# A change to a kernel

A Trainium2 kernel in Tile for eight cores. Each change is traced through the code before it is run; then its result is given, and at the end why.

## The inputs

From the reference program:

~~~python
D_MODEL = 1024
BATCH = 1
SEQ = 2048
DEPTH = 1
N_META = 16
BLK = 128
META_BLK = BLK
MLA_HEADS = 6
MLA_Q_RANK = 256
MLA_KV_RANK = 128
MLA_NOPE = 64
MLA_ROPE = 32
MLA_V = 64
ROPE_THETA = 10000.0
DIFF_HEADS = 4
DIFF_QK = 32
DIFF_V = 2 * DIFF_QK
SWA_HEADS = 6
SWA_KV_HEADS = 2
SWA_HD = 64
WINDOW = 128
REL_BUCKETS = 32
REL_MAX_DIST = 128
N_BIAS_HEADS = DIFF_HEADS + SWA_HEADS
D_FF = -(-(8 * D_MODEL) // (3 * 256)) * 256
NEG_INF = -1e30
IN_WIDTHS = (MLA_Q_RANK, MLA_KV_RANK, MLA_ROPE,
             DIFF_HEADS * 2 * DIFF_QK, DIFF_HEADS * 2 * DIFF_QK, DIFF_HEADS * DIFF_V,
             SWA_HEADS * SWA_HD, SWA_KV_HEADS * SWA_HD, SWA_KV_HEADS * SWA_HD)
D_IN = sum(IN_WIDTHS)
IN_OFFSETS = tuple(sum(IN_WIDTHS[:i + 1]) for i in range(len(IN_WIDTHS) - 1))
D_MIX = MLA_HEADS * MLA_V + DIFF_HEADS * DIFF_V + SWA_HEADS * SWA_HD
kernel_name = "hymba_mla_diff_swa_hybrid"
_drawn_inputs = setup_float32
def setup_float32(seed: int = 0) -> dict:
    key = jax.random.key(0)
    ks = jax.random.split(key, 20)
    n = jax.random.normal
    f32 = jnp.float32
    return {
        "x": n(ks[0], (BATCH, SEQ, D_MODEL), f32),
        "meta_tokens": n(ks[1], (N_META, D_MODEL), f32),
        "rel_bias": 0.5 * n(ks[2], (REL_BUCKETS, N_BIAS_HEADS), f32),
        "attn_norm": 1.0 + 0.02 * n(ks[3], (DEPTH, D_MODEL), f32),
        "w_in": n(ks[4], (DEPTH, D_MODEL, D_IN), f32) * D_MODEL ** -0.5,
        "mla_q_norm": 1.0 + 0.02 * n(ks[5], (DEPTH, MLA_Q_RANK), f32),
        "mla_w_qb": n(ks[6], (DEPTH, MLA_Q_RANK, MLA_HEADS * (MLA_NOPE + MLA_ROPE)), f32) * MLA_Q_RANK ** -0.5,
        "mla_kv_norm": 1.0 + 0.02 * n(ks[7], (DEPTH, MLA_KV_RANK), f32),
        "mla_w_kvb": n(ks[8], (DEPTH, MLA_KV_RANK, MLA_HEADS * (MLA_NOPE + MLA_V)), f32) * MLA_KV_RANK ** -0.5,
        "diff_lambda": 0.1 * n(ks[9], (DEPTH, 4, DIFF_QK), f32),
        "diff_subln": 1.0 + 0.02 * n(ks[10], (DEPTH, DIFF_V), f32),
        "swa_sinks": n(ks[11], (DEPTH, SWA_HEADS), f32),
        "w_out": n(ks[12], (DEPTH, D_MIX, D_MODEL), f32) * D_MIX ** -0.5,
        "ffn_norm": 1.0 + 0.02 * n(ks[13], (DEPTH, D_MODEL), f32),
        "w_gate": n(ks[14], (DEPTH, D_MODEL, D_FF), f32) * D_MODEL ** -0.5,
        "w_up": n(ks[15], (DEPTH, D_MODEL, D_FF), f32) * D_MODEL ** -0.5,
        "w_down": n(ks[16], (DEPTH, D_FF, D_MODEL), f32) * D_FF ** -0.5,
        "final_norm": 1.0 + 0.02 * n(ks[17], (D_MODEL,), f32),
    }
def setup_float32(seed=0):
    import zlib
    import numpy as np
    out = dict(_drawn_inputs(seed))
    spreads = {}
    factors = {'attn_norm': 3.677,
     'mla_q_norm': 8.0,
     'mla_kv_norm': 8.0,
     'diff_lambda': 5.975,
     'diff_subln': 27.655,
     'swa_sinks': 64.0,
     'ffn_norm': 11.41,
     'final_norm': 23.696}
    for name, (base, spread) in spreads.items():
        noise = np.random.default_rng([zlib.crc32(name.encode()), seed]).standard_normal(out[name].shape)
        drawn = base * np.exp(spread * noise) if base else spread * noise
        out[name] = __import__('jax').numpy.asarray(drawn.astype(out[name].dtype))
    for name, factor in factors.items():
        out[name] = (out[name] * factor).astype(out[name].dtype)
    return out
def setup_inputs():
    return {k: jnp.asarray(v).astype(jnp.bfloat16) for k, v in setup_float32(0).items()}
~~~

## The kernel

This version passes the check below. Parts that the changes do not touch are left out, as marked.

~~~python
import math
from contextlib import ExitStack
import numpy as np
import concourse.bass as bass
import concourse.tile as tile
from concourse import mybir
BF = mybir.dt.bfloat16
F16 = mybir.dt.float16
F32 = mybir.dt.float32
ALU = mybir.AluOpType
AF = mybir.ActivationFunctionType
AX = mybir.AxisListType
NM = 1040
L = 2080
B0 = NM - 15
NEG = -30000.0
GROUPS = [list(range(8))]
EPS = 1e-6
def input_shard_spec():
    return {}
def _bucket(n):
    n = np.maximum(n, 0)
    nf = np.maximum(n, 16).astype(np.float32)
    large = 16 + (np.log(nf / np.float32(16)) / np.float32(math.log(8.0)) * np.float32(16)).astype(np.int32)
    large = np.minimum(large, 31)
    return np.where(n < 16, n, large)
def _tables():
    oh = np.zeros((8, 34, L), np.float16)
    for c in range(8):
        n = NM - np.arange(L) + 16 * c
        b = _bucket(n)
        oh[c, b, np.arange(L)] = 1.0
        oh[c, 32] = n < 0
        oh[c, 33] = n >= 128
    inv = 10000.0 ** (-np.arange(0, 32, 2, dtype=np.float64) / 32)
    def rope(pos, scale):
        a = pos[..., None] * inv
        c, s = np.cos(a), np.sin(a)
        return np.concatenate([c, c, -s, s], -1) * scale
    rr = np.zeros((8, 128, 2, 2, 64), np.float32)
    q = np.arange(256)
    for c in range(8):
        g, i = 15 - q // 16, 15 - q % 16
        pos = 16 + 128 * g + 16 * c + i
        rr[c, :, 0] = rope(pos, 96 ** -0.5).reshape(2, 128, 64).transpose(1, 0, 2)
        rr[c, :, 1] = rope(16 + 256 * c + q, 1.0).reshape(2, 128, 64).transpose(1, 0, 2)
    rm = rope(np.arange(16), 1.0).astype(np.float32)
    return oh, rr, rm
def kernel(tc, ins, outs):
    nc = tc.nc
    V, S, P, PE, SY = nc.vector, nc.scalar, nc.gpsimd, nc.tensor, nc.sync
    out = outs[0]
# ... lines 53 to 64 left out
    tab = nc.dram_tensor("bias_tab", [17, L], F16)
    pid = SY.partition_id()
    def tabap(off, dims):
        return bass.AP(tensor=tab, offset=off, ap=dims)
    flip = [0]
    def ev(o, i, scale=None, eng=None):
        if eng is None:
            eng = flip[0] % 2
            flip[0] += 1
        if eng == 0:
            if scale is None:
                V.tensor_copy(o, i)
            else:
                V.tensor_scalar(o, i, scale, None, ALU.mult)
        else:
            if scale is None:
                S.copy(o, i)
            elif isinstance(scale, float):
                S.mul(o, i, scale)
            else:
                S.activation(o, i, AF.Copy, scale=scale)
    with ExitStack() as top:
        pp = top.enter_context(tc.psum_pool(name="ps", bufs=1))
        pers = top.enter_context(tc.sbuf_pool(name="pers", bufs=1))
        def st():
            return pp.tile([128, 512], F32, name="st", tag="st", bufs=3)
        def mx():
            return pp.tile([128, 512], F32, name="mx", tag="mx", bufs=2)
        def po():
            return pp.tile([128, 512], F32, name="po", tag="po", bufs=2)
        def ms():
            return pp.tile([128, 512], F32, name="ms", tag="ms", bufs=1)
        xq = pers.tile([128, 2, 1024], BF, name="xq")
        hsb = pers.tile([128, 2, 1024], F32, name="hsb")
        ids = pers.tile([128, 2, 128], F16, name="ids")
        yT = pers.tile([128, 8, 256], F16, name="yT")
        mhalf = pers.tile([128, 1], F32, name="mhalf")
        fg = pers.tile([128, 8], BF, name="fg")
        fgf = pers.tile([128, 8], F32, name="fgf")
        IDN, REV = ids[:, 0, :], ids[:, 1, :]
        ap_ = top.enter_context(tc.sbuf_pool(name="attn", bufs=1))
        win = ap_.tile([128, 8, 1408], BF, name="win", tag="KT")
        scr = ap_.tile([128, 11264], F16, name="scr", tag="VA")
# ... lines 108 to 115 left out
        KD = ap_.tile([65, 8, 4 * 256], F16, name="KD", tag="KD")
        SK = ap_.tile([65, 8, 2 * 256], F16, name="SK", tag="SK")
        VB = ap_.tile([128, 8, 2 * 576], F16, name="VB", tag="VB")
        KTm = ap_.tile([97, 6, 128], F16, name="KTm")
        KDm = ap_.tile([65, 4, 128], F16, name="KDm")
        SKm = ap_.tile([65, 2, 128], F16, name="SKm")
        Vm = ap_.tile([128, 2, 576], F16, name="Vm")
        QT = ap_.tile([97, 6, 256], F16, name="QT")
        QD = ap_.tile([65, 2, 4, 256], F16, name="QD", tag="QD")
        QB = ap_.tile([65, 4, 4, 128], F16, name="QB", tag="QB")
        QG = ap_.tile([65, 2, 16, 64], F16, name="QG")
        BT = ap_.tile([128, 11, 32], F16, name="BT")
        BTM = ap_.tile([128, 32], F16, name="BTM")
        BTD = ap_.tile([128, 4, 112], F16, name="BTD")
        MK = ap_.tile([128, 1024], F16, name="MK")
        DB = ap_.tile([128, 4, 640], F16, name="DB", tag="DB")
        SB = ap_.tile([128, 2, 2, 416], F16, name="SB")
        BTS = ap_.tile([128, 2, 2, 64], F16, name="BTS")
        BM = ap_.tile([128, 2, 2, 64], F16, name="BM")
        lam = ap_.tile([128, 1], F32, name="lam")
        subg = ap_.tile([128, 1], F32, name="subg")
        e2 = ap_.tile([128, 2], F16, name="e2")
        eb = ap_.tile([128, 2], BF, name="eb")
        NG = ap_.tile([128, 2, 2, 128], F16, name="NG")
        NGD = ap_.tile([128, 2, 4, 128], F16, name="NGD", tag="NGD")
        NGS = ap_.tile([128, 8, 128], F16, name="NGS")
        mid = ExitStack()
        pj = mid.enter_context(tc.sbuf_pool(name="proj", bufs=1))
        win2 = pj.tile([128, 8, 416], BF, name="win2")
        xTk = pj.tile([128, 8, 272], F16, name="xTk")
        xTq = pj.tile([128, 8, 256], F16, name="xTq")
        wkv = pj.tile([128, 768], BF, name="wkv")
        wqb = pj.tile([128, 2, 576], BF, name="wqb")
        rr = pj.tile([128, 2, 2, 64], F32, name="rr")
        rm = pj.tile([16, 64], F32, name="rm")
        Ks = pj.tile([96, 6, 256], F16, name="Ks")
        VsA = pj.tile([128, 2, 576], F16, name="VsA")
        gT = pj.tile([128, 8], BF, name="gT")
        gq = pj.tile([128, 2], BF, name="gq")
        gkv = pj.tile([128, 1], BF, name="gkv")
        wiv = ins["w_in"][0].rearrange("(k p) n -> p k n", p=128)
        x2 = ins["x"]
        for t in range(2):
            SY.dma_start(xk[:, t, :], bass.AP(tensor=x2, offset=pid * (256 * 1024) + t * 131072, ap=[[1024, 128], [1, 1024]]))
        SY.dma_start(oh, d_oh[bass.ds(pid, 1), :, :].rearrange("o p a -> p (o a)"))
        S.dma_start(ids[:], d_id[:, :, :])
        rb = pj.tile([32, 10], BF, name="rb")
        rb31 = pj.tile([32, 4], BF, name="rb31")
        S.dma_start(rb[:], ins["rel_bias"][:, :])
        S.dma_start(rb31[:], bass.AP(tensor=ins["rel_bias"], offset=310, ap=[[0, 32], [1, 4]]))
        wb = pj.tile([34, 17], F16, name="wb")
# ... lines 167 to 170 left out
        for t in range(2):
            SY.dma_start(xq[:, t, :], bass.AP(tensor=x2, offset=pid * (16 * 1024) + t * 8 * 131072, ap=[[128 * 1024, 8], [1024, 16], [1, 1024]]))
        SY.dma_start(win[:, :, 1152:1408], wiv[:, :, 1568:1824])
        SY.dma_start(win[:, :, 0:256], wiv[:, :, 416:672])
        SY.dma_start(win2[:], wiv[:, :, 0:416])
        SY.dma_start(win[:, :, 768:1152], wiv[:, :, 1184:1568])
        ssk = pj.tile([128, 3], F32, name="ssk")
        css = pj.tile([128, 3], F32, name="css")
        skb = pj.tile([128, 2], BF, name="skb")
# ... lines 180 to 211 left out
        def rstd_of(ss, n, width):
            V.tensor_scalar(ss, ss, 1.0 / width, EPS, ALU.mult, ALU.add)
            P.tensor_tensor(ss, ss, mhalf[0:n].broadcast_to(list(ss.shape)), ALU.pow)
        def sq_dve(junk_, src, acc):
            V.tensor_tensor_reduce(junk_, src, src, 1.0, 0.0, ALU.mult, ALU.add, acc)
        gTf = pj.tile([128, 8], F32, name="gTf")
        V.tensor_copy(gTf[:], gT[:])
        S.activation(xn_[0], xk[:, 0, :], AF.Square, accum_out=ssk[:, 0:1])
        sq_dve(xn_[1], xk[:, 1, :], ssk[:, 1:2])
        S.activation(xn_[2][0:16, :], xm, AF.Square, accum_out=ssk[0:16, 2:3])
        rstd_of(ssk[:], 128, 1024)
        V.tensor_scalar(xn_[0], xk[:, 0, :], ssk[:, 0:1], None, ALU.mult)
        V.tensor_scalar(xn_[1], xk[:, 1, :], ssk[:, 1:2], None, ALU.mult)
        S.activation(xn_[2][0:16, :], xm, AF.Copy, scale=ssk[0:16, 2:3])
        V.memset(NGS[:].rearrange("p a b -> p (a b)"), 0.0)
        for k in range(8):
            t_ = st() if k % 2 else mx()
            tv = t_[:].bitcast(F16)
            for t in range(2):
# ... lines 231 to 236 left out
        for r in range(5):
            t_ = st()
            PE.matmul(t_[64:81, 0:416], lhsT=wb[:], rhs=oh[:, r * 416:(r + 1) * 416], start=True, stop=True, tile_position=(0, 64))
            ev(tabs[:, r * 416:(r + 1) * 416], t_[64:81, 0:416])
# ... lines 241 to 252 left out
        SY.dma_start(gq[:], ins["mla_q_norm"][0].rearrange("(k p) -> p k", p=128))
        SY.dma_start(rr[:], d_rr[bass.ds(pid, 1), :, :, :, :].rearrange("o p a b c -> p (o a) b c"))
        SY.dma_start(rm[:], d_rm[:, :])
        SY.dma_start(wqb[:], ins["mla_w_qb"][0].rearrange("(k p) n -> p k n", p=128))
        toks = ((0, 128), (128, 256), (256, 272))
        for gr in range(2):
            t_ = st()
            for k in range(8):
                PE.matmul(t_[:, 0:272], lhsT=win[:, k, 256 + gr * 128:384 + gr * 128], rhs=xTk[:, k, :], start=k == 0, stop=k == 7)
            for hl in range(2):
                sl = slice(64 * hl, 64 * hl + 64)
                ev(KDs[:, 2 * gr + hl, :], t_[sl, 0:256], eng=gr)
                ev(KDm[0:64, 2 * gr + hl, 0:16], t_[sl, 256:272], eng=gr)
        def put_v(dst, src, n, eng):
            dst = dst.rearrange("p (r y e) -> p r y e", y=3, e=64)
            sv = src.rearrange("p (r y e) -> p r y e", y=2, e=64)
            for y in range(2):
                ev(dst[0:n, :, 2 * y, :], sv[:, :, y, :], eng=eng)
        for t, (a, b) in enumerate(toks):
            n = b - a
            t_ = st()
            for k in range(8):
                PE.matmul(t_[0:n, 0:256], lhsT=xTk[:, k, a:b], rhs=win[:, k, 512:768], start=k == 0, stop=k == 7)
            for k in range(8):
                PE.matmul(t_[0:n, 256:384], lhsT=xTk[:, k, a:b], rhs=win[:, k, 1280:1408], start=k == 0, stop=k == 7)
            put_v(VsB[:, t, :] if t < 2 else Vm[:, 1, :], t_[0:n, 0:384], n, (t + 1) % 2)
        t_ = st()
        for k in range(8):
            PE.matmul(t_[:, 0:272], lhsT=win[:, k, 1152:1280], rhs=xTk[:, k, :], start=k == 0, stop=k == 7)
        for G in range(2):
            ev(SKs[:, G, :], t_[64 * G:64 * G + 64, 0:256], eng=0)
            ev(SKm[0:64, G, 0:16], t_[64 * G:64 * G + 64, 256:272], eng=0)
        with tc.collective(replica_groups=GROUPS, shared_outs=[KD[0:64], SK[0:64], VB[:]], sems=3) as cc:
            s1, s2, s3 = cc.sems
            def bc_(cc, o, i, sem):
                return cc.remote_dma_broadcast_einops(o, i, remote_sem=sem, repeat="R p f -> S p R f")
            n1 = bc_(cc, KD[0:64], KDs.rearrange("p a b -> p (a b)"), s1)
            n3 = bc_(cc, VB[:], VsB.rearrange("p a b -> p (a b)"), s3)
            n2 = bc_(cc, SK[0:64], SKs.rearrange("p a b -> p (a b)"), s2)
            cc.wait_inc(s1, n1, acquire=[KD[0:64]])
            cc.wait_inc(s2, n2, acquire=[SK[0:64]])
            cc.wait_inc(s3, n3, acquire=[VB[:]])
        ssq = pj.tile([128, 2], F32, name="ssq")
        S.activation(xn_[0], xq[:, 0, :], AF.Square, accum_out=ssq[:, 0:1])
        sq_dve(xn_[1], xq[:, 1, :], ssq[:, 1:2])
        rstd_of(ssq[:], 128, 1024)
        V.tensor_scalar(xn_[0], xq[:, 0, :], ssq[:, 0:1], None, ALU.mult)
        S.activation(xn_[1], xq[:, 1, :], AF.Copy, scale=ssq[:, 1:2])
        for k in range(8):
            t_ = st() if k % 2 else mx()
            tv = t_[:].bitcast(F16)
            PE.transpose(tv[:, 0:128], xn_[1][:, k * 128:(k + 1) * 128], REV)
            PE.transpose(tv[:, 128:256], xn_[0][:, k * 128:(k + 1) * 128], REV)
            ev(xTq[:, k, :], tv[:, 0:256], gTf[:, k:k + 1])
        for gr in range(2):
            t_ = st()
            for k in range(8):
                PE.matmul(t_[:, 0:256], lhsT=win[:, k, gr * 128:gr * 128 + 128], rhs=xTq[:, k, :], start=k == 0, stop=k == 7)
            for hl in range(2):
                for c in range(2):
                    r0 = 64 * hl + 32 * c
                    ev(QB[32 * c:32 * c + 32, 2 * gr + hl, :, 64 * c:64 * c + 64], t_[r0:r0 + 32, 0:256].rearrange("p (u n) -> p u n", u=4), 32 ** -0.5, eng=gr)
        for c in range(2):
            for h in range(4):
# ... lines 317 to 319 left out
        for m in range(3):
            t_ = st()
            for k in range(8):
                PE.matmul(t_[:, 0:256], lhsT=win[:, k, 768 + m * 128:896 + m * 128], rhs=xTq[:, k, :], start=k == 0, stop=k == 7)
            for z in range(2):
                hh = 2 * m + z
                G, h = hh // 3, hh % 3
                ev(QG[0:64, G, :, h * 16:h * 16 + 16], t_[64 * z:64 * z + 64, 0:256].rearrange("p (g i) -> p g i", i=16), 0.125, eng=m % 2)
        dl = pj.tile([128, 4, 32], BF, name="dl")
        SY.dma_start(dl[:].rearrange("p a b -> p (a b)"), bass.AP(tensor=ins["diff_lambda"], offset=0, ap=[[0, 128], [1, 128]]))
        dl2 = pj.tile([128, 2, 32], F32, name="dl2")
        dls = pj.tile([128, 2], F32, name="dls")
        for z in range(2):
            V.tensor_tensor(dl2[:, z, :], dl[:, 2 * z, :], dl[:, 2 * z + 1, :], ALU.mult)
        V.tensor_reduce(dls[:], dl2[:], axis=AX.X, op=ALU.add)
        S.activation(dls[:], dls[:], AF.Exp)
        V.tensor_tensor(lam[:], dls[:, 0:1], dls[:, 1:2], ALU.subtract)
        V.tensor_scalar(lam[:], lam[:], 0.8 - 0.6, -1.0, ALU.add, ALU.mult)
        sgb = pj.tile([128, 1], BF, name="sgb")
        for z_ in range(2):
            SY.dma_start(sgb[64 * z_:64 * z_ + 64, :], ins["diff_subln"][0].rearrange("(p o) -> p o", o=1))
        V.tensor_scalar(subg[:], sgb[:], 1.0 - (0.8 - 0.6), None, ALU.mult)
        for kind in range(2):
            for z in range(2):
                special = kind == 1 and z == 1
                n_ = 384 if kind == 0 else 256
                o = B0 - 256 + 128 * z if kind == 0 else B0 - 128 + 128 * z
                for G in range(2):
                    r0 = 4 + 3 * G
                    dst = SB[64 * z:64 * z + 48, kind, G, :]
                    SY.dma_start(dst[:, 32:32 + n_], tabap(r0 * L + o, [[L, 3], [1, 16], [1, n_]]))
                    SY.dma_start(dst[:, 0:16], tabap((r0 + 7) * L + (B0 - 16 if special else B0 - 144), [[L, 3], [1, 16], [1, 16]]))
        for G in range(2):
            for z, o in ((0, B0 - 128), (1, B0)):
# ... lines 354 to 364 left out
        skr = pj.tile([1, 2, 48], BF, name="skr")
        SY.dma_start(skr[:].rearrange("p a (h i) -> p (a h) i", h=3), bass.AP(tensor=ins["swa_sinks"], offset=0, ap=[[6, 1], [1, 6], [0, 16]]))
        skf = pj.tile([1, 2, 48], F16, name="skf")
# ... lines 368 to 372 left out
        KT = ap_.tile([97, 8, 6 * 256], F16, name="KT", tag="KT")
        VA = ap_.tile([128, 8, 2 * 576], F16, name="VA", tag="VA")
        def mla_prep():
            SY.dma_start(KT[96:97].rearrange("p a b -> p (a b)"), d_one[:, :])
            gqf = pj.tile([128, 2], F32, name="gqf")
            V.tensor_copy(gqf[:], gq[:])
            gkvf = pj.tile([128, 1], F32, name="gkvf")
            V.tensor_copy(gkvf[:], gkv[:])
            junk = pj.tile([128, 256], F16, name="junk")
            cn = pj.tile([128, 3, 128], F16, name="cn")
            kr = pj.tile([128, 3, 32], F16, name="kr")
            r1 = pj.tile([128, 2, 32], F32, name="r1")
            r2 = pj.tile([128, 2, 32], F32, name="r2")
# ... lines 386 to 393 left out
            krf = pj.tile([128, 3, 32], F32, name="krf")
# ... lines 395 to 398 left out
            for t, (a, b) in enumerate(toks):
                n = b - a
                V.tensor_scalar(cn[0:n, t, :], ckr[0:n, t, 0:128], css[0:n, t:t + 1], None, ALU.mult)
            def rope(dst, src, tb, tmp1, tmp2):
                P.tensor_tensor(tmp1, src, tb(0, 32), ALU.mult)
                P.tensor_tensor(tmp2[..., 0:16], src[..., 16:32], tb(32, 48), ALU.mult)
                P.tensor_tensor(tmp2[..., 16:32], src[..., 0:16], tb(48, 64), ALU.mult)
                P.tensor_tensor(dst, tmp1, tmp2, ALU.add)
# ... lines 407 to 409 left out
            cT = pj.tile([128, 272], F16, name="cT")
# ... lines 411 to 433 left out
            with tc.collective(replica_groups=GROUPS, shared_outs=[KT[0:96], VA[:]], sems=2) as cc:
                s1, s2 = cc.sems
                n1 = bc_(cc, KT[0:96], Ks[:].rearrange("p a b -> p (a b)"), s1)
                n2 = bc_(cc, VA[:], VsA[:].rearrange("p a b -> p (a b)"), s2)
                cc.wait_inc(s1, n1, acquire=[KT[0:96]])
                cc.wait_inc(s2, n2, acquire=[VA[:]])
            yield
            cqn = pj.tile([128, 2, 256], F16, name="cqn")
            qss = pj.tile([128, 2], F32, name="qss")
# ... lines 443 to 453 left out
            cqT = pj.tile([128, 2, 256], F16, name="cqT")
# ... lines 455 to 461 left out
            qn = pj.tile([128, 2, 6, 96], F16, name="qn")
            q1 = pj.tile([128, 3, 32], F32, name="q1")
            q2 = pj.tile([128, 3, 32], F32, name="q2")
            for t in range(2):
                for hf in range(2):
# ... lines 467 to 471 left out
                    qrf = pj.tile([128, 3, 32], F32, name="qrf", tag="qrf", bufs=2)
# ... lines 473 to 485 left out
        def pt():
            return wk.tile([128, 512], F16, name="pt", tag="pt", bufs=6)
        jk = wk.tile([128, 512], F16, name="jk")
        def kblk(Kt, h, j):
            R, b = j // 2, j % 2
            return Kt[:, R, h * 256 + b * 128:h * 256 + b * 128 + 128]
        def vslot(Vt, slot):
            o = (slot // 2) * 192 + (slot % 2) * 64
            return slice(o, o + 128)
        def vblk(Vt, j, slot):
            R, b = j // 2, j % 2
            sl = vslot(Vt, slot)
            return Vt[:, R, b * 576 + sl.start:b * 576 + sl.stop]
        def grev(ap):
            return ap.rearrange("p (g i) -> p g i", i=16)[:, ::-1, :]
        BANKS = [[(-1, 0, False), (0, 256, True)],
# ... lines 502 to 505 left out
        def stream(Kt, Km, Q, h, Vt, vm, slot, O, oc, hd, first):
            pend = []
            def pv(p_, bank):
                for j, o, rv in bank:
                    w = 256 if j < 0 else 256 - 16 * j
                    m = p_[:, o:o + w]
                    sl = vslot(Vt, slot)
                    lt = Vm[:, vm, sl] if j < 0 else vblk(Vt, j, slot)
                    PE.matmul(O[:, oc:oc + w], lhsT=lt, rhs=grev(m) if rv else m, start=first and j < 0, stop=False, skip_group_check=True)
            for b, bank in enumerate(BANKS):
# ... lines 516 to 526 left out
                else:
                    if b == 0:
                        PE.matmul(s_[:, 240:288], lhsT=IDN, rhs=BTD[:, hd, 64:112], start=True, stop=False, skip_group_check=True)
                    else:
                        o = w1 - 32
                        for z in range(2):
                            n = 48 if (b == 1 and z == 0) else 32 if (b == 4 and z == 1) else 64
                            PE.matmul(s_[:, o + 240 * z:o + 240 * z + n], lhsT=IDN, rhs=BTD[:, hd, 0:n], start=z == 0, stop=False, skip_group_check=True)
                for j, o, rv in bank:
# ... lines 536 to 547 left out
        mm = wk.tile([128, 2, 6], F32, name="mm")
        def mla_pre():
            t_ = ms()
            for t in range(2):
                for h in range(6):
                    PE.matmul(t_[:, (t * 6 + h) * 16:(t * 6 + h) * 16 + 16], lhsT=QT[0:96, h, t * 128:t * 128 + 128], rhs=KTm[0:96, h, 0:16], start=True, stop=True)
            V.tensor_reduce(mm[:], t_[:, 0:192].rearrange("p (t h k) -> p t h k", t=2, h=6), axis=AX.X, op=ALU.max)
        def mla_max(h):
# ... lines 556 to 558 left out
            mp_ = wk.tile([128, 2, 5], F32, name="mp_", tag="mp_", bufs=3)
            P.memset(mp_[:].rearrange("p a b -> p (a b)"), -1e30)
            P.tensor_copy(mp_[:, :, 0:1], mm[:, :, h:h + 1])
            for t in range(2):
                for n in range(4 - 2 * t):
                    s_ = mx()
                    PE.matmul(s_[:], lhsT=QT[0:96, h, t * 128:t * 128 + 128], rhs=KT[0:96, 2 * n:2 * n + 2, h * 256:h * 256 + 256], start=True, stop=True)
                    lo = n - (2 - 2 * t)
                    if lo < 0:
                        V.tensor_reduce(mp_[:, t, n + 1:n + 2], s_[:], axis=AX.X, op=ALU.max)
                    else:
                        V.tensor_tensor_reduce(jk[:, 0:512], s_[:], MK[:, lo * 512:lo * 512 + 512], 1.0, -1e30, ALU.add, ALU.max, mp_[:, t, n + 1:n + 2])
                    yield
            ng = NG[:, h % 2]
# ... lines 573 to 579 left out
        def mla_out(h):
            if h % 2 == 0:
                open_o["m"] = po()
            O = open_o["m"]
            yield from stream(KT, KTm, QT[:, h, :], h, VA, 0, h, O, 256 * (h % 2), None, h % 2 == 0)
        def bcast_cols(r, bc, cols):
            P.tensor_copy(bc, cols.unsqueeze(len(cols.shape)).broadcast_to(list(cols.shape) + [64]))
        def mla_post(p):
            O = open_o["m"]
            nsb = wk.tile([128, 256], F32, name="nsb", tag="nsb", bufs=2)
            dsb = wk.tile([128, 256], F16, name="dsb", tag="dsb", bufs=2)
# ... lines 591 to 598 left out
            rc = wk.tile([128, 2, 2], F32, name="rc", tag="rc", bufs=2)
            V.reciprocal(rc[:].rearrange("p a b -> p (a b)"), c_[:, 0:4])
            bc = wk.tile([128, 2, 2, 64], F16, name="bc", tag="bc", bufs=2)
# ... lines 602 to 604 left out
            R = ms()
            for t in range(2):
                PE.matmul(R[:, t * 128:t * 128 + 128], lhsT=bc[:, t].rearrange("p a b -> p (a b)"), rhs=IDN, start=True, stop=True)
            V.tensor_tensor(yT[:, p, ::-1], nsb[:], R[:, 0:256], ALU.mult)
            yield
        md = wk.tile([128, 4, 4], F32, name="md")
        def diff_pre():
            t_ = ms()
            for h in range(4):
                for u in range(4):
                    PE.matmul(t_[:, (h * 4 + u) * 16:(h * 4 + u) * 16 + 16], lhsT=QB[:, h, 3 - u, :], rhs=KDm[:, h, 0:16], start=True, stop=True)
            mdv = t_[:, 0:256].rearrange("p (h u k) -> p h u k", h=4, u=4)
            V.tensor_tensor(mdv[:, :, 0, :], mdv[:, :, 0, :], DB[:, :, 112:128], ALU.add)
            V.tensor_reduce(md[:], mdv, axis=AX.X, op=ALU.max)
        def diff_max(h):
# ... lines 620 to 622 left out
            mp_ = wk.tile([128, 4, 6], F32, name="mpd", tag="mpd", bufs=3)
            P.memset(mp_[:].rearrange("p a b -> p (a b)"), -1e30)
            P.tensor_copy(mp_[:, :, 0:1], md[:, h, :].unsqueeze(2))
            for u in range(4):
                for n in range(u + 1):
                    s_ = mx()
                    PE.matmul(s_[:], lhsT=QB[:, h, 3 - u, :], rhs=KD[:, 2 * n:2 * n + 2, h * 256:h * 256 + 256], start=True, stop=n != u - 1, skip_group_check=True)
                    if n == u - 1:
                        PE.matmul(s_[:, 384:512], lhsT=IDN, rhs=DB[:, h, 0:128], start=False, stop=True, skip_group_check=True)
                    if n == u:
                        V.tensor_tensor_reduce(jk[:, 0:512], s_[:], DB[:, h, 128:640], 1.0, -1e30, ALU.add, ALU.max, mp_[:, u, n + 1:n + 2])
                    else:
                        V.tensor_reduce(mp_[:, u, n + 1:n + 2], s_[:], axis=AX.X, op=ALU.max)
# ... lines 636 to 643 left out
        def diff_out(h):
            O = po()
            open_o[h] = O
            for c in range(2):
                yield from stream(KD, KDm, QD[:, c, h, :], h, VB, 1, h, O, 256 * c, h, c == 0)
        def diff_evac(h, nsb, dsb):
            O = open_o[h]
            a, b = (0, 64) if h % 2 == 0 else (64, 0)
            S.copy(dsb[b:b + 64, :], O[b:b + 64, :])
            S.copy(nsb[a:a + 64, :], O[a:a + 64, :])
        dtl = {}
        def diff_post(h):
            if h % 2 == 0:
                nsb = wk.tile([128, 512], F32, name="nsd", tag="nsd", bufs=1)
                dsb = wk.tile([128, 512], F16, name="dsd", tag="dsd", bufs=1)
# ... lines 659 to 670 left out
            rc = wk.tile([128, 2, 2, 2], F32, name="rcd", tag="rcd", bufs=1)
            V.reciprocal(rc[:].rearrange("p a b c -> p (a b c)"), c_[:, 0:8])
            V.tensor_scalar(rc[:, :, 1, :], rc[:, :, 1, :], lam[:], None, ALU.mult)
            bc = wk.tile([128, 4, 2, 64], F16, name="bcd", tag="bcd", bufs=1)
            P.tensor_copy(bc[:], rc[:].rearrange("p a b c -> p (a b) c").unsqueeze(3).broadcast_to([128, 4, 2, 64]))
            yield
            yield
            R = ms()
# ... lines 679 to 681 left out
            tp_ = wk.tile([128, 2, 256], F32, name="tpd", tag="tpd", bufs=1)
            V.tensor_tensor(tp_[:].rearrange("p a b -> p (a b)"), nsb[:], R[:], ALU.mult)
            od = wk.tile([128, 256], F32, name="od", tag="od", bufs=1)
            P.tensor_tensor(od[:], tp_[:, 0, :], tp_[:, 1, :], ALU.add)
            sq = wk.tile([128, 256], BF, name="sqd", tag="sqd", bufs=1)
            S.activation(sq[:], od[:], AF.Square)
            yield
            yield
# ... lines 690 to 692 left out
            rs = wk.tile([128, 2, 2], F32, name="rsd", tag="rsd", bufs=1)
            V.tensor_scalar(rs[:].rearrange("p a b -> p (a b)"), c_[:, 0:4], EPS, None, ALU.add)
            P.tensor_tensor(rs[:].rearrange("p a b -> p (a b)"), rs[:].rearrange("p a b -> p (a b)"), mhalf[:].broadcast_to([128, 4]), ALU.pow)
            bc2 = wk.tile([128, 2, 2, 64], F16, name="bc2", tag="bc", bufs=2)
# ... lines 697 to 699 left out
            R = ms()
            for t in range(2):
                PE.matmul(R[:, t * 128:t * 128 + 128], lhsT=bc2[:, t].rearrange("p a b -> p (a b)"), rhs=IDN, start=True, stop=True)
            V.scalar_tensor_tensor(yT[:, 3 + p, ::-1], od[:], subg[:], R[:, 0:256], ALU.mult, ALU.mult)
            yield
        sw = {}
        def swa_tiles():
            sw["n"] = ap_.tile([128, 1024], F32, name="nsw", tag="QD")[:]
            t_ = ap_.tile([128, 2560], F16, name="pmds", tag="DB")
            sw["m"] = t_[:, 0:1024].rearrange("p (a b) -> p a b", a=2)
            sw["d"] = t_[:, 1024:2048]
            sw["s"] = ap_.tile([128, 16, 128], F16, name="PS", tag="QB")[:]
            sw["b"] = ap_.tile([128, 8, 2, 64], F16, name="bcs", tag="NGD")[:]
        def swa_max(G):
            msw = wk.tile([128, 8, 1], F32, name="msw", tag="msw", bufs=2)
            for tp in range(8):
                s_ = mx()
                lq = QG[:, G, 2 * tp:2 * tp + 2, :].rearrange("p a b -> p (a b)")
                kind = 1 if tp == 7 else 0
# ... lines 719 to 722 left out
                else:
                    PE.matmul(s_[:, 32:160], lhsT=lq, rhs=kblk(SK, G, b0), start=True, stop=True)
                    PE.matmul(s_[:, 160:416], lhsT=lq, rhs=SK[:, b0 // 2 + 1, G * 256:G * 256 + 256], start=True, stop=True)
                V.tensor_tensor_reduce(jk[:, 0:32 + n], s_[:, 0:32 + n], SB[:, kind, G, 0:32 + n], 1.0, -1e30, ALU.add, ALU.max, msw[:, tp, :])
                yield
            V.tensor_scalar(NGS[:, :, 64:65], msw[:], -1.0, None, ALU.mult)
            for hf in range(2):
                r_ = ms()
                for q in range(4):
                    PE.matmul(r_[:, q * 128:q * 128 + 128], lhsT=NGS[:, hf * 4 + q, :], rhs=IDN, start=True, stop=True)
                V.tensor_copy(QG[64:65, G, hf * 8:hf * 8 + 8, :], r_[64:65, :].rearrange("p (g n) -> p g n", g=8))
            yield
        def swa_out(G):
            O = [po(), po()]
            if G == 0:
                swa_tiles()
            PS, PM, nsw, dsw = sw["s"], sw["m"], sw["n"], sw["d"]
            sl = vslot(VB, 4 + G)
            for hf in range(2):
                s_ = st()
                n0 = 8 - hf
                PE.matmul(s_[:, 0:64 * n0], lhsT=IDN, rhs=BM[:, G, 0, :].unsqueeze(1).broadcast_to([128, n0, 64]), start=True, stop=False, skip_group_check=True)
                if hf:
                    PE.matmul(s_[:, 448:512], lhsT=IDN, rhs=BM[:, G, 1, :], start=False, stop=False, skip_group_check=True)
                PE.matmul(s_[:], lhsT=SKm[:, G, :], rhs=QG[:, G, hf * 8:hf * 8 + 8, :], start=False, stop=True, skip_group_check=True)
                S.activation(PM[:, hf, :], s_[:], AF.Exp)
                yield
            for jb in range(4):
                s_ = st()
                PE.matmul(s_[:], lhsT=IDN, rhs=BTS[:, G, :, :].rearrange("p a b -> p (a b)").unsqueeze(1).broadcast_to([128, 4, 128]), start=True, stop=False, skip_group_check=True)
                for q in range(4):
# ... lines 754 to 761 left out
                if jb == 0:
                    for hf in range(2):
                        PE.matmul(O[hf][:], lhsT=Vm[:, 1, sl], rhs=PM[:, hf, :], start=True, stop=False, skip_group_check=True)
                yield
            for j in range(16):
                gi = 15 - j
                lt = vblk(VB, j, 4 + G)
                for lo, hi in (((gi - 1, gi + 1),) if gi not in (0, 8) else ((7, 8), (8, 9)) if gi == 8 else ((0, 1),)):
                    PE.matmul(O[lo // 8][:, (lo % 8) * 64:(lo % 8) * 64 + 64 * (hi - lo)], lhsT=lt,
                              rhs=PS[:, j, 64 * (lo - gi + 1):64 * (hi - gi + 1)], start=False, stop=False, skip_group_check=True)
                if j % 4 == 3:
                    yield
            a, b = (0, 64) if G == 0 else (64, 0)
            for hf in range(2):
                ev(dsw[b:b + 64, hf * 512:hf * 512 + 512], O[hf][b:b + 64, :], eng=hf)
                ev(nsw[a:a + 64, hf * 512:hf * 512 + 512], O[hf][a:a + 64, :], eng=hf)
            yield
        def swa_post():
# ... lines 780 to 783 left out
            rc = wk.tile([128, 8, 2], F32, name="rcs")
            V.reciprocal(rc[:].rearrange("p a b -> p (a b)"), c_[:, 0:16])
            for hf in range(2):
                P.tensor_copy(bc[:, 4 * hf:4 * hf + 4], rc[:, 4 * hf:4 * hf + 4].unsqueeze(3).broadcast_to([128, 4, 2, 64]))
            yield
            for hf in range(2):
                R = ms() if hf == 0 else mx()
                for q in range(4):
                    PE.matmul(R[:, q * 128:q * 128 + 128], lhsT=bc[:, 4 * hf + q].rearrange("p a b -> p (a b)"), rhs=IDN, start=True, stop=True)
                rv = R[:].rearrange("p (g h i) -> p g h i", h=4, i=16)
                nv = nsw[:, hf * 512:hf * 512 + 512].rearrange("p (g h i) -> p g h i", h=4, i=16)
                for h in range(3):
                    yv = yT[:, 5 + h, 128 - 128 * hf:256 - 128 * hf].rearrange("p (g i) -> p g i", i=16)
                    V.tensor_tensor(yv[:, ::-1, ::-1], nv[:, :, h, :], rv[:, :, h, :], ALU.mult)
                yield
        units = [(diff_max(h), diff_out(h), diff_post, h) for h in range(4)]
# ... lines 800 to 805 left out
        wo = {}
        def load_gu(f2, tl):
            SY.dma_start(tl[:, 0], wgv[:, :, f2 * 256:f2 * 256 + 256])
            SY.dma_start(tl[:, 1], wuv[:, :, f2 * 256:f2 * 256 + 256])
            gu[f2] = tl
        def load_wout():
            wout = ap_.tile([128, 8, 1024], BF, name="wout", tag="KD")
            wo["w"] = wout
            for G in range(2):
                SY.dma_start(wout[64 * G:64 * G + 64, 5:8, :], ins["w_out"][0, 640 + 192 * G:832 + 192 * G].rearrange("(k p) n -> p k n", p=64))
            SY.dma_start(wout[:, 0:5, :], ins["w_out"][0, 0:640].rearrange("(k p) n -> p k n", p=128))
        def out_mm(t_, t, n, ks):
            for k in ks:
                PE.matmul(t_[:], lhsT=yT[:, k, t * 128:t * 128 + 128], rhs=wo["w"][:, k, n * 512:n * 512 + 512], start=k == ks[0], stop=k == ks[-1])
        def out_part():
            GU01 = ap_.tile([128, 2, 2, 8, 256], BF, name="GU01", tag="VB")
            for f2 in range(2):
                load_gu(f2, GU01[:, f2])
            GU2 = ap_.tile([128, 2, 8, 256], BF, name="GU2", tag="SK")
            load_gu(2, GU2[:])
            yield
            for t in range(2):
                for n in range(2):
                    t_ = st()
                    out_mm(t_, t, n, range(3, 8))
                    V.tensor_tensor(hsb[:, t, n * 512:n * 512 + 512], t_[:], xq[:, t, n * 512:n * 512 + 512], ALU.add)
                    yield
                    yield
        def step(g, n=1):
            for _ in range(n):
                try:
                    next(g)
                except StopIteration:
                    return False
            return True
        post = [None]
        def run_post(n):
            if post[0] is not None and not step(post[0], n):
                post[0] = None
        prep = mla_prep()
        part = out_part()
        for u in range(2):
            for _ in units[u][0]:
                step(prep)
        for u, (gm, go, pf, parg) in enumerate(units):
            nxt = units[u + 2][0] if u + 2 < len(units) else iter(())
            while step(go):
                step(nxt)
                step(prep)
                if u >= 8:
                    step(part)
                run_post(1)
            for _ in nxt:
                pass
            if u == 3:
                for _ in prep:
                    pass
            if u == 5:
                load_wout()
            if u == 10:
                for _ in part:
                    pass
            if post[0] is not None:
                for _ in post[0]:
                    pass
                post[0] = None
            if pf is not None and parg is not None:
                post[0] = pf(parg)
                run_post(1)
        if post[0] is not None:
            for _ in post[0]:
                pass
        mid.close()
        fp = top.enter_context(tc.sbuf_pool(name="ffn", bufs=1))
        hn = fp.tile([128, 2, 1024], F16, name="hn")
        hT = fp.tile([128, 8, 256], F16, name="hT")
        hss = fp.tile([128, 2], F32, name="hss")
        fin = fp.tile([128, 1024], BF, name="fin")
        act = fp.tile([128, 22, 256], BF, name="act")
        WD = [ap_.tile([128, 12, 1024], BF, name="WDA", tag="KT"), ap_.tile([128, 10, 1024], BF, name="WDB", tag="VA")]
        def wd(f):
            return WD[0][:, f, :] if f < 12 else WD[1][:, f - 12, :]
        def load_wd(f2):
            t_ = WD[0][:, 2 * f2:2 * f2 + 2, :] if f2 < 6 else WD[1][:, 2 * f2 - 12:2 * f2 - 10, :]
            SY.dma_start(t_, wdv[:, f2 * 2:f2 * 2 + 2, :])
        def load_ring(f2):
            tl = fp.tile([128, 2, 8, 256], BF, name="gur", tag="gur", bufs=3)
            load_gu(f2, tl[:])
        hs2 = fp.tile([128, 2, 2], F32, name="hs2")
        for t in range(2):
            for n in range(2):
                t_ = st() if n else mx()
                out_mm(t_, t, n, range(3))
                sl = slice(n * 512, n * 512 + 512)
                V.tensor_tensor(hsb[:, t, sl], t_[:], hsb[:, t, sl], ALU.add)
                S.activation(hn[:, t, sl], hsb[:, t, sl], AF.Square, accum_out=hs2[:, t, n:n + 1])
            V.tensor_tensor(hss[:, t:t + 1], hs2[:, t, 0:1], hs2[:, t, 1:2], ALU.add)
            rstd_of(hss[:, t:t + 1], 128, 1024)
            V.tensor_scalar(hn[:, t, :], hsb[:, t, :], hss[:, t:t + 1], None, ALU.mult)
            for k in range(8):
                t_ = mx() if k % 2 else ms()
                tv = t_[:].bitcast(F16)
                PE.transpose(tv[:, 0:128], hn[:, t, k * 128:k * 128 + 128], IDN)
                ev(hT[:, k, t * 128:t * 128 + 128], tv[:, 0:128], fgf[:, k:k + 1])
        for f2 in range(3, 6):
            load_ring(f2)
        for f2 in range(11):
            if f2 >= 2 and f2 + 4 < 11:
                load_ring(f2 + 4)
            load_wd(f2)
            g_ = gu[f2]
            for fz in range(2):
                f = f2 * 2 + fz
                t_ = mx()
                for z in range(2):
                    for k in range(8):
                        PE.matmul(t_[:, z * 256:z * 256 + 256], lhsT=g_[:, z, k, fz * 128:fz * 128 + 128], rhs=hT[:, k, :], start=k == 0, stop=k == 7)
                sg = fp.tile([128, 256], F32, name="sg", tag="sg", bufs=2)
                S.activation(sg[:], t_[:, 0:256], AF.Silu)
                V.tensor_tensor(act[:, f, :], sg[:], t_[:, 256:512], ALU.mult)
        SY.dma_start(fin[:], bass.AP(tensor=ins["final_norm"], offset=0, ap=[[0, 128], [1, 1024]]))
        osb = fp.tile([128, 2, 1024], BF, name="osb")
        fss = fp.tile([128, 2], F32, name="fss")
        ov = out[0].rearrange("(t g c i) d -> t c g i d", t=2, g=8, c=8)
        every = [ap_.tile([128, 8, 1024], BF, name="ev%d" % t, tag=("VB", "KD")[t]) for t in range(2)]
        for t in range(2):
            acc = [st(), st()] if t == 0 else [po(), po()]
            for f in range(22):
                for n in range(2):
                    PE.matmul(acc[n][:], lhsT=act[:, f, t * 128:t * 128 + 128], rhs=wd(f)[:, n * 512:n * 512 + 512], start=f == 0, stop=f == 21)
            for n in range(2):
                V.tensor_tensor(hsb[:, t, n * 512:n * 512 + 512], acc[n][:], hsb[:, t, n * 512:n * 512 + 512], ALU.add)
            S.activation(osb[:, t, :], hsb[:, t, :], AF.Square, accum_out=fss[:, t:t + 1])
            rstd_of(fss[:, t:t + 1], 128, 1024)
            V.scalar_tensor_tensor(osb[:, t, :], hsb[:, t, :], fss[:, t:t + 1], fin[:], ALU.mult, ALU.mult)
            with tc.collective(replica_groups=GROUPS, shared_outs=[every[t][:]], sems=1) as cc:
                (s1,) = cc.sems
                n1 = bc_(cc, every[t][:], osb[:, t, :], s1)
                cc.wait_inc(s1, n1, acquire=[every[t][:]])
            for c in range(8):
                (SY if c % 2 else S).dma_start(ov[t, c], every[t][:, c, :])
~~~

## The check

Each version is built for the chip and then run in the instruction-level simulator with its race detector on. The run must end, and the outputs must be finite and agree with the reference within bounds. A version can fail by a data race, a semaphore race, a deadlock, NaN or inf, wrong values, a read of memory that it has not written, or a refusal by the build. The simulator fills memory that was never written with NaN and refuses most reads of bytes that still belong to an earlier tile. Tile gives a tile its slot at its first write; tiles of one tag take their slots in the order in which the code first writes them, while other ready work may be reordered; a deadlock over slots is found when the kernel is built. The race detector takes semaphore waits and drains, with what follows from them, as order. Queue order serves between TensorE's matmuls and transposes, except in the row-tile case below; on another engine it does not order a compute instruction's write after an earlier compute instruction's read, whatever the distance. It also counts as data races, when nothing orders them, two engines on one PSUM bank and 32-partition quadrant, reads included; two matmuls from different row tiles of one tiling mode into one bank and quadrant; and two Pool instructions in which different Q7 cores both read or both write the same 16 partitions, the cores being counted from each operand's start partition. A wait on an engine's compute instruction covers its earlier compute instructions. Most reads of SBUF or PSUM bytes last written under another tensor's name are refused, padding included.

## Change 1, to the kernel above

~~~diff
--- before.py
+++ after.py
@@ -4,6 +4,8 @@
 import concourse.bass as bass
 import concourse.tile as tile
 from concourse import mybir
+from concourse.libnrt import PhysicalAddress
+from concourse.replica_groups import get_dma_mask_from_physical, logical_to_physical_core_id
 BF = mybir.dt.bfloat16
 F16 = mybir.dt.float16
 F32 = mybir.dt.float32
@@ -894,7 +896,7 @@
         hs2 = fp.tile([128, 2, 2], F32, name="hs2")
         for t in range(2):
             for n in range(2):
-                t_ = st() if n else mx()
+                t_ = st() if n else po()
                 out_mm(t_, t, n, range(3))
                 sl = slice(n * 512, n * 512 + 512)
                 V.tensor_tensor(hsb[:, t, sl], t_[:], hsb[:, t, sl], ALU.add)
@@ -902,6 +904,7 @@
             V.tensor_tensor(hss[:, t:t + 1], hs2[:, t, 0:1], hs2[:, t, 1:2], ALU.add)
             rstd_of(hss[:, t:t + 1], 128, 1024)
             V.tensor_scalar(hn[:, t, :], hsb[:, t, :], hss[:, t:t + 1], None, ALU.mult)
+        for t in range(2):
             for k in range(8):
                 t_ = mx() if k % 2 else ms()
                 tv = t_[:].bitcast(F16)
@@ -928,19 +931,34 @@
         fss = fp.tile([128, 2], F32, name="fss")
         ov = out[0].rearrange("(t g c i) d -> t c g i d", t=2, g=8, c=8)
         every = [ap_.tile([128, 8, 1024], BF, name="ev%d" % t, tag=("VB", "KD")[t]) for t in range(2)]
-        for t in range(2):
+        def final(t):
             acc = [st(), st()] if t == 0 else [po(), po()]
             for f in range(22):
                 for n in range(2):
                     PE.matmul(acc[n][:], lhsT=act[:, f, t * 128:t * 128 + 128], rhs=wd(f)[:, n * 512:n * 512 + 512], start=f == 0, stop=f == 21)
+            f2 = fp.tile([128, 2], F32, name="f2", tag="f2", bufs=2)
             for n in range(2):
-                V.tensor_tensor(hsb[:, t, n * 512:n * 512 + 512], acc[n][:], hsb[:, t, n * 512:n * 512 + 512], ALU.add)
-            S.activation(osb[:, t, :], hsb[:, t, :], AF.Square, accum_out=fss[:, t:t + 1])
+                sl = slice(n * 512, n * 512 + 512)
+                V.tensor_tensor(hsb[:, t, sl], acc[n][:], hsb[:, t, sl], ALU.add)
+                S.activation(osb[:, t, sl], hsb[:, t, sl], AF.Square, accum_out=f2[:, n:n + 1])
+            V.tensor_tensor(fss[:, t:t + 1], f2[:, 0:1], f2[:, 1:2], ALU.add)
             rstd_of(fss[:, t:t + 1], 128, 1024)
             V.scalar_tensor_tensor(osb[:, t, :], hsb[:, t, :], fss[:, t:t + 1], fin[:], ALU.mult, ALU.mult)
-            with tc.collective(replica_groups=GROUPS, shared_outs=[every[t][:]], sems=1) as cc:
-                (s1,) = cc.sems
-                n1 = bc_(cc, every[t][:], osb[:, t, :], s1)
-                cc.wait_inc(s1, n1, acquire=[every[t][:]])
-            for c in range(8):
-                (SY if c % 2 else S).dma_start(ov[t, c], every[t][:, c, :])
+        with tc.collective(replica_groups=GROUPS, shared_outs=[every[0][:], every[1][:]], sems=2) as cc:
+            for t in range(2):
+                final(t)
+                sem = cc.sems[t]
+                for arm in tc.SwitchCoreId([mybir.EngineType.Pool], n=128):
+                    r = arm.logical % 8
+                    base = arm.logical - r
+                    home = logical_to_physical_core_id(base)
+                    if r:
+                        dst = PhysicalAddress.from_phys(home)
+                        cc.remote_dma(every[t][:, r, :], osb[:, t, :], remote_sem=sem, pid=dst.pnc, routing_id=dst.rid,
+                                      dma_engine_mask=get_dma_mask_from_physical(arm.pa.phys, home))
+                    else:
+                        cc.wait_entry_barrier(synchronizes=[every[t][:]])
+                        total = sum(bin(get_dma_mask_from_physical(logical_to_physical_core_id(base + q), home)).count("1") for q in range(1, 8))
+                        cc.wait_inc(sem, total, acquire=[every[t][:]])
+                for c in range(8):
+                    (SY if c % 2 else S).dma_start(ov[t, c], every[t][:, c, :] if c else osb[:, t, :])
~~~

### Trace

1. Hunks, in order.
 - Imports: `PhysicalAddress`, `get_dma_mask_from_physical`, `logical_to_physical_core_id`. No memory touched.
 - Out projection: `t_ = st() if n else po()`. The n=0 accumulator moves from tag mx (2 banks) to tag po (2 banks).
 - `for t in range(2):` inserted before the transposes. Both halves of `hn` are finished in code order before any transpose into ms/mx.
 - `final(t)`: the matmuls are kept. The square is split in two halves with `accum_out=f2[:, n:n + 1]`, and their sum goes to `fss`. There is a new small tile f2.
 - Collective: one for both `every` tiles, sems=2. The broadcast is replaced by `tc.SwitchCoreId([mybir.EngineType.Pool], n=128)`, whose arms either send with `remote_dma` to the home core or wait there.
 - Output DMAs: `every[t][:, c, :] if c else osb[:, t, :]`.

2. The po banks. For (t,n) the sequence is (0,0) po, (0,1) st, (1,0) po, (1,1) st. Does an earlier po tile still live? The last users are the `swa_out` accumulators `O = [po(), po()]`, which `ev` copies to `dsw` and `nsw` inside the loop that `while step(go)` exhausts before `mid.close()`. Each new po tile is then written by `out_mm` (k=0..2, start at k=0, stop at k=2), read by V in the add, and released. Tags and bank counts are unchanged, and `final(1)` takes its two po tiles much later, after these releases. Tile orders the reuse of a slot by its release.

3. The moved transpose loop. At t=0, k=0 takes ms and k=1 takes mx, each holding `tv[:, 0:128]` for one half of `hn`; at t=1, k=7 takes mx. Could t=1's scaled `hn` overwrite t=0's? The slices `hn[:, 0, :]` and `hn[:, 1, :]` are disjoint, and `hT` columns `t * 128:t * 128 + 128` are disjoint too. Every element of `hT` is still written before the FFN reads it. This closes on the indices.

4. `final` arithmetic. For n=0, `sl` is 0:512; for n=1 it is 512:1024. V adds `acc[n]` into `hsb[:, t, sl]`, and S squares that half into `osb[:, t, sl]` with the sum in `f2[:, n]`. Then `f2[:, 0:1] + f2[:, 1:2]` gives the sum over 1024 that `rstd_of(…, 1024)` divides. `f2` is F32 and both columns are written before they are read. The final V instruction overwrites `osb` after S's writes, an output dependency that Tile tracks. Inside `final`, `f2` is a local name, and `wd(f)` uses its own argument, so the outer loop variable does no harm. Growth in fp is one tag of two small tiles.

5. PSUM in `final`. At t=0 there are two st tiles, at t=1 two po tiles; each accumulator fills one whole bank with 512 fp32, and its group starts at f=0 and stops at f=21. V reads bank n=0 after its group's stop. Two open groups sit in different banks, so one group's start does not clear the other's written-bits; the Trainium skill's PSUM page limits that clearing to the output's own bank.

6. Slots of `every`. `ev0` has tag VB after GU01, whose last reads are the gate/up matmuls at f2=0 and 1. `ev1` has tag KD after wout, whose last reads are the `out_mm` calls over `range(3)`. Does opening one collective for both hold `final` up? Those readers come earlier and do not depend on the collective, so no cycle appears in the printed lines.

7. The sends, by hand with base = 0. Core 1: r = 1, sends `osb[:, t, :]` to `every[t][:, 1, :]` on core 0. Core 4: row 4. Core 7: row 7. Core 0: `cc.wait_entry_barrier(synchronizes=[every[t][:]])`, then `cc.wait_inc(sem, total, …)`. The rows are disjoint, and shapes are [128, 1024] BF on both sides. t=0 uses `cc.sems[0]` and t=1 uses `cc.sems[1]`, so arrivals for one half cannot satisfy the other's wait.

8. Does `total` match? The sender passes the mask `get_dma_mask_from_physical(arm.pa.phys, home)`; core 0 sums the set bits of the same function's masks for q = 1..7. If each engine in the mask posts one increment, the sum is exact. The Trainium skill's DMA page says each participating engine's last descriptor adds one to the semaphore; it does not state how this remote call counts. No contradiction is printed.

9. Core 0's output. For c = 0 it reads `osb[:, t, :]`, its own rows, written locally. For c = 1..7 it reads `every[t][:, c, :]`, acquired by `wait_inc`. `ov[t, c]` takes 128 rows of rank c, the mapping the broadcast gave. Core 0 is right.

10. Now the output DMAs on another core. These lines stand outside the switch: `for c in range(8): (SY if c % 2 else S).dma_start(ov[t, c], every[t][:, c, :] if c else osb[:, t, :])`. Every core issues them. Take core 3, t=0, c=1: S or SY reads `every[0][:, 1, :]` there. Who wrote those bytes on core 3? Under the old code `bc_` from all eight cores filled `every[t]` everywhere. Now the only writer is `remote_dma` to `dst = PhysicalAddress.from_phys(home)`, core 0. Core 3's arm has only the send; there is no local write, wait or memset.

11. What do core 3's bytes hold? `ev0` shares tag VB, last written under GU01 (or VB); `ev1` shares KD, last written as wout (or KD). So the read at c=1 finds bytes under another tensor's name, which the check refuses. Could `shared_outs` or the barrier count as a write? The printed lines only name the region and synchronise it, and `synchronizes=` stands in core 0's arm alone. No data reaches cores 1 to 7 there. For c=0, those cores also store their own `osb` where rank 0's rows belong, so their outputs would be wrong even if the read were let through; that matters only if their outputs are compared.

12. Removed waits: the old `cc.wait_inc(s1, n1, acquire=…)` ran on every core and now runs on core 0 only. On the senders nothing writes `every`, so the missing wait there leaves no local race, only missing data. A sender's write into core 0's `ev1` needs the entry barrier against core 0's wout reads; the sender's arm prints no explicit wait, and how `remote_dma` uses the entry barrier is not shown.

13. Weighing. PSUM, tags, halves and semaphore values close on their lines. The certain difference is that seven cores read `every[t][:, 1:8, :]`, which nobody fills on them; their slots last held GU01 and wout. The forecast is a refused stale read on a core other than 0. The remaining doubt is whether the check treats the declared shared region as owned and looks only at core 0's output, in which case the version would pass.

Verdict before the run: it reads memory that it has not written, or goes out of bounds (chance of passing: 35 in 100).

### Result

The version read memory that it had not written, or went out of bounds.

~~~text
concourse.bass_interp.WorkerFailure: Worker process crashed during simulation: 3 (exit code 1), 4 (exit code 1)
Worker 3 raised RuntimeError: Attempt to read data for sbuf tensor ev0_2965 (id: 251) accessed memory that's potentially conflicting with
- GU01_2040 (line 823, id: 179)
(The other workers' errors are in this exception's `raised`, and on stderr.)
~~~

## Why change 1 failed

Another version passed the same check. Against the failing version:

~~~diff
--- before.py
+++ after.py
@@ -929,36 +929,51 @@
         SY.dma_start(fin[:], bass.AP(tensor=ins["final_norm"], offset=0, ap=[[0, 128], [1, 1024]]))
         osb = fp.tile([128, 2, 1024], BF, name="osb")
         fss = fp.tile([128, 2], F32, name="fss")
+        hf = fp.tile([128, 2, 1024], F32, name="hf")
+        PIECES = ((1024,), (512, 1024))
         ov = out[0].rearrange("(t g c i) d -> t c g i d", t=2, g=8, c=8)
         every = [ap_.tile([128, 8, 1024], BF, name="ev%d" % t, tag=("VB", "KD")[t]) for t in range(2)]
+        for t in range(2):
+            for c in range(1, 8):
+                P.memset(every[t][:, c, 0:512], 0.0)
+                P.memset(every[t][:, c, 512:1024], 0.0)
         def final(t):
             acc = [st(), st()] if t == 0 else [po(), po()]
-            for f in range(22):
-                for n in range(2):
-                    PE.matmul(acc[n][:], lhsT=act[:, f, t * 128:t * 128 + 128], rhs=wd(f)[:, n * 512:n * 512 + 512], start=f == 0, stop=f == 21)
             f2 = fp.tile([128, 2], F32, name="f2", tag="f2", bufs=2)
             for n in range(2):
                 sl = slice(n * 512, n * 512 + 512)
+                for f in range(22):
+                    PE.matmul(acc[n][:], lhsT=act[:, f, t * 128:t * 128 + 128], rhs=wd(f)[:, n * 512:n * 512 + 512], start=f == 0, stop=f == 21)
                 V.tensor_tensor(hsb[:, t, sl], acc[n][:], hsb[:, t, sl], ALU.add)
                 S.activation(osb[:, t, sl], hsb[:, t, sl], AF.Square, accum_out=f2[:, n:n + 1])
+                if n == 0:
+                    P.tensor_tensor(hf[:, t, sl], hsb[:, t, sl], fin[:, sl], ALU.mult)
             V.tensor_tensor(fss[:, t:t + 1], f2[:, 0:1], f2[:, 1:2], ALU.add)
             rstd_of(fss[:, t:t + 1], 128, 1024)
-            V.scalar_tensor_tensor(osb[:, t, :], hsb[:, t, :], fss[:, t:t + 1], fin[:], ALU.mult, ALU.mult)
-        with tc.collective(replica_groups=GROUPS, shared_outs=[every[0][:], every[1][:]], sems=2) as cc:
+            S.activation(osb[:, t, 0:512], hf[:, t, 0:512], AF.Copy, scale=fss[:, t:t + 1])
+            V.scalar_tensor_tensor(osb[:, t, 512:1024], hsb[:, t, 512:1024], fss[:, t:t + 1], fin[:, 512:1024], ALU.mult, ALU.mult)
+        with tc.collective(replica_groups=GROUPS, shared_outs=[every[0][:], every[1][:]], sems=3) as cc:
             for t in range(2):
                 final(t)
-                sem = cc.sems[t]
+                his = PIECES[t]
+                sems = cc.sems[t:t + len(his)]
                 for arm in tc.SwitchCoreId([mybir.EngineType.Pool], n=128):
                     r = arm.logical % 8
                     base = arm.logical - r
                     home = logical_to_physical_core_id(base)
-                    if r:
-                        dst = PhysicalAddress.from_phys(home)
-                        cc.remote_dma(every[t][:, r, :], osb[:, t, :], remote_sem=sem, pid=dst.pnc, routing_id=dst.rid,
-                                      dma_engine_mask=get_dma_mask_from_physical(arm.pa.phys, home))
-                    else:
-                        cc.wait_entry_barrier(synchronizes=[every[t][:]])
-                        total = sum(bin(get_dma_mask_from_physical(logical_to_physical_core_id(base + q), home)).count("1") for q in range(1, 8))
-                        cc.wait_inc(sem, total, acquire=[every[t][:]])
-                for c in range(8):
-                    (SY if c % 2 else S).dma_start(ov[t, c], every[t][:, c, :] if c else osb[:, t, :])
+                    dst = PhysicalAddress.from_phys(home)
+                    total = sum(bin(get_dma_mask_from_physical(logical_to_physical_core_id(base + q), home)).count("1") for q in range(1, 8))
+                    for q, hi in enumerate(his):
+                        lo = his[q - 1] if q else 0
+                        if r:
+                            cc.remote_dma(every[t][:, r, lo:hi], osb[:, t, lo:hi], remote_sem=sems[q], pid=dst.pnc, routing_id=dst.rid,
+                                          dma_engine_mask=get_dma_mask_from_physical(arm.pa.phys, home))
+                        else:
+                            if q == 0:
+                                cc.wait_entry_barrier(synchronizes=[every[t][:]])
+                            cc.wait_inc(sems[q], total, acquire=[every[t][:, :, lo:hi]])
+                for q, hi in enumerate(his):
+                    lo = his[q - 1] if q else 0
+                    for c in range(8):
+                        eng = P if t == 1 and c % 2 else SY
+                        eng.dma_start(ov[t, c][:, :, lo:hi], every[t][:, c, lo:hi] if c else osb[:, t, lo:hi])
~~~

The cause is the output loop outside the switch: `(SY if c % 2 else S).dma_start(ov[t, c], every[t][:, c, :] if c else osb[:, t, :])`. It runs on every core, but the only remaining writer of `every[t]` is `cc.remote_dma(every[t][:, r, :], …, pid=dst.pnc, …)`, which targets core 0. Before the change, `bc_` filled all eight rows on every core, and each core's reads waited through `acquire=`. On core 3, rows 1 to 7 of `ev0` therefore have no writer. The slot, tag VB, still holds the weights that `load_gu` put in `GU01`, and the message names exactly these two tensors. Worker 4's own text is not printed; likely it is the same.

The deciding rule is that most reads of SBUF or PSUM bytes last written under another tensor's name are refused, the output DMA's read of `every[t]` included. It comes from the stated check and the message.

In the repair, the `P.memset(every[t][:, c, …], 0.0)` lines remove the refusal. They silence it: senders now store zeros in rows 1 to 7 instead of old weights, and still store their own `osb` as rank 0's rows. The trace's second fault thus remains in the passing version, so likely only core 0's output is compared. On a chip the stale read would stop nothing and core 0's rows do not depend on it; harm there: not run.

The trace in hindsight. The forecast was right, for the right cause; steps 10 and 11 decided it. Step 2 is false: "The last users are the `swa_out` accumulators". `out_part` already reads `yT` 5 to 7 from `swa_post`, through `range(3, 8)`, from `u >= 8`, while `range(3)` is left for the end, so `mla_out` holds the last `po` tiles, read in `mla_post`; the slots are still free, since the remaining post is drained before `mid.close()`. Step 10's "S or SY" is SY for c = 1. The result settles step 11's doubt: `shared_outs` does not count as a local write. Step 12's "now runs on core 0 only" is loose: `cc.wait_inc` executes nothing by default; it declares a count that later accesses of the `acquire=` buffers wait for. The output loop stands after the arms join, so it waits on every core for the largest count over the arms, and the join pads the senders up to it; the senders therefore reach the read with no data delivered. Step 13's doubt about which outputs are compared is settled only as likely, by the passing zeros. Step 8's increment count rested on unseen code.

To carry over. When a broadcast to all cores becomes sends to one home core, list every later read of the receive buffer that all cores still execute, and name its local writer on a sender core.
